# A change to a kernel

A Trainium2 kernel in Tile. Each change is traced through the code before it is run; then its result is given, and at the end why.

## The inputs

From the reference program:

~~~python
D_MODEL = 1024
BATCH = 1
SEQ = 1024
DEPTH = 1
CHUNK = 64
Q_BLOCK = 128
HEAD_DIM = 64
FOX_HEADS = 8
SB_HEADS = 8
FOX_WIDTH = FOX_HEADS * HEAD_DIM
SB_WIDTH = SB_HEADS * HEAD_DIM
MIX_WIDTH = FOX_WIDTH + SB_WIDTH
IN_SPLITS = (FOX_WIDTH, FOX_WIDTH, FOX_WIDTH, FOX_WIDTH, FOX_HEADS,
             SB_WIDTH, SB_WIDTH, SB_WIDTH, SB_WIDTH)
IN_WIDTH = 4 * FOX_WIDTH + FOX_HEADS + 4 * SB_WIDTH
DEEPNORM_ALPHA = (2.0 * DEPTH) ** 0.25
DEEPNORM_BETA = (8.0 * DEPTH) ** -0.25
LN_EPS = 1e-5
kernel_name = "hybrid_fox_stickbreaking_deepnorm_adaln"
_drawn_inputs = setup_inputs
def setup_inputs(seed: int = 0) -> dict:
    key = jax.random.key(seed)
    ks = jax.random.split(key, 16)
    x = jax.random.normal(ks[0], (BATCH, SEQ, D_MODEL), jnp.float32)
    c = jax.random.normal(ks[1], (BATCH, D_MODEL), jnp.float32)
    w_ada = jax.random.normal(ks[2], (DEPTH, D_MODEL, 3 * D_MODEL), jnp.float32) * (0.5 * D_MODEL ** -0.5)
    b_ada = 0.02 * jax.random.normal(ks[3], (DEPTH, 3 * D_MODEL), jnp.float32)
    col_scale = []
    for idx, w in enumerate(IN_SPLITS):
        is_value = idx in (2, 6)
        col_scale.append(jnp.full((w,), DEEPNORM_BETA if is_value else 1.0, jnp.float32))
    col_scale = jnp.concatenate(col_scale)
    w_in = jax.random.normal(ks[4], (DEPTH, D_MODEL, IN_WIDTH), jnp.float32) * (D_MODEL ** -0.5) * col_scale
    b_f = 2.0 + 0.5 * jax.random.normal(ks[5], (DEPTH, FOX_HEADS), jnp.float32)
    w_out = jax.random.normal(ks[6], (DEPTH, MIX_WIDTH, D_MODEL), jnp.float32) * (MIX_WIDTH ** -0.5) * DEEPNORM_BETA
    ln_g = 1.0 + 0.02 * jax.random.normal(ks[7], (DEPTH, D_MODEL), jnp.float32)
    ln_b = 0.02 * jax.random.normal(ks[8], (DEPTH, D_MODEL), jnp.float32)
    return {"x": x, "c": c, "w_ada": w_ada, "b_ada": b_ada, "w_in": w_in, "b_f": b_f,
            "w_out": w_out, "ln_g": ln_g, "ln_b": ln_b}
def setup_inputs(seed=0):
    import zlib
    import numpy as np
    out = dict(_drawn_inputs(seed))
    spreads = {}
    factors = {'b_ada': 8.0, 'b_f': 64.0, 'ln_g': 8.19, 'ln_b': 8.56}
    for name, (base, spread) in spreads.items():
        noise = np.random.default_rng([zlib.crc32(name.encode()), seed]).standard_normal(out[name].shape)
        drawn = base * np.exp(spread * noise) if base else spread * noise
        out[name] = __import__('jax').numpy.asarray(drawn.astype(out[name].dtype))
    for name, factor in factors.items():
        out[name] = (out[name] * factor).astype(out[name].dtype)
    return out
~~~

## The kernel

This version passes the check below. Parts that the changes do not touch are left out, as marked.

~~~python
from contextlib import ExitStack
import concourse.bass as bass
import concourse.tile as tile
from concourse import mybir
from concourse.masks import make_identity
from concourse._compat import with_exitstack
F32 = mybir.dt.float32
F32R = mybir.dt.float32r
F16 = mybir.dt.float16
BF16 = mybir.dt.bfloat16
AF = mybir.ActivationFunctionType
ALU = mybir.AluOpType
P = 128
SEQ = 1024
D = 1024
NB = 8
NPAIR = 8
# ... lines 18 to 23 left out
UP = 2.0 ** 15
FIRST_CROSSED = 2
@with_exitstack
def tile_hybrid_layer(
# ... lines 28 to 36 left out
    w_vf: bass.AP,
    w_v: bass.AP,
# ... lines 39 to 43 left out
):
    nc = tc.nc
    cp = ctx.enter_context(tc.tile_pool(name="const", bufs=1))
    sb = ctx.enter_context(tc.tile_pool(name="sb", bufs=1))
    ps = ctx.enter_context(tc.tile_pool(name="ps", bufs=1, space=bass.MemoryType.PSUM))
    dr = ctx.enter_context(tc.tile_pool(name="dr", bufs=1, space=bass.MemoryType.DRAM))
    def big(tag, bufs, name, dt=F32, shape=None):
        return sb.tile(shape or [P, 1024], dt, tag=tag, bufs=bufs, name=name)
    def att_tile(name, dt=F32):
        return big("att", 6, name, dt)
    def pt_tile(name, dt=F32R, shape=None):
        return big("pt", 3, name, dt, shape or [P, 2, 1024])
    def acc_tile(name):
# ... lines 57 to 66 stand in the diff
    FGATE = 7
    FLOG = 8
    FROW = 16
# ... lines 70 to 75 stand in the diff
            stack.enter_context(tc.issue_after(i.ins))
        return stack
    ident = cp.tile([P, P], F32, tag="ident", name="ident")
    make_identity(nc, ident)
    causal = cp.tile([P, P], F32, tag="causal", name="causal")
# ... lines 81 to 83 left out
    ones = cp.tile([P, 1], F32, tag="ones", name="ones")
    nc.gpsimd.memset(ones, 1.0)
# ... lines 86 to 92 left out
    mhalf = cp.tile([P, 1], F32, tag="mhalf", name="mhalf")
    nc.gpsimd.memset(mhalf, -0.5)
    y_dr = dr.tile([NPAIR, P, SEQ], F32, tag="y_dr", name="y_dr")
    wo_dr = dr.tile([2, NPAIR, P, D], F32, tag="wo_dr", name="wo_dr")
    f_dr = dr.tile([8, SEQ], F32, tag="f_dr", name="f_dr")
    def raw_tile(name):
        return sb.tile([P, 528], F32, tag="wraw", bufs=2, name=name)
    def ring_w(key):
        return [sb.tile([P, 528], F32R, tag=tag, bufs=RING, name=f"{tag}_{key}") for tag in ("whi", "wlo")]
    def fetch_w(key, src, n, scale=None, home=None):
        raw = raw_tile(f"raw_{key}")[:, :n]
        nc.sync.dma_start(raw, src)
        if scale is not None:
            nc.gpsimd.tensor_tensor(raw, raw, scale, op=ALU.mult)
        hi, lo = home or ring_w(key)
        nc.gpsimd.tensor_scalar(hi[:, :n], raw, 1.0, 1.0, op0=ALU.mult, op1=ALU.mult)
        nc.gpsimd.tensor_tensor(lo[:, :n], raw, hi.bitcast(F32)[:, :n], op=ALU.subtract)
        return hi, lo
    def fetch_half(p, m, h):
        return fetch_w(f"{p}_{m}_{h}", w_qkg[p, m, h], 512)
# ... lines 113 to 121 left out
    def load_x(t):
        if t == 6:
            late_x.append(pt_tile("x_67", F32))
        xi = att_tile(f"x_{t}") if t < 6 else late_x[0][:, t - 6, :]
        nc.sync.dma_start(xi, x[t * P:(t + 1) * P, :])
        xt.append(xi)
    def load_ss(kb):
        t = sb.tile([P, 2, D], F32, tag="v", bufs=3, name=f"wss_{kb}")
# ... lines 130 to 133 left out
        wss_sb.append(t)
# ... lines 135 to 143 left out
    nc.gpsimd.tensor_tensor(sc, cm, c_sb, op=ALU.mult)
    sc_all = s_tile("sc_all")
    def busy(n, acc, m=4):
        for _ in range(n):
            nc.tensor.matmul(acc.rearrange("p (a b) -> p a b", a=4)[:, :m, :], ident,
                             ident.rearrange("p (a b) -> p a b", a=1).to_broadcast([P, m, P]),
                             start=True, stop=True)
    busy(WARM[0], sc_all[:, 0, :])
    for kt in range(NB):
        nc.tensor.matmul(sc_all[:, kt // 4, kt % 4 * P:][:, :P], sc[:, kt:kt + 1].to_broadcast([P, P]), ident,
                         start=True, stop=True)
    powed, aggr = [None], [None]
    def ln_finish(st, name):
        mv = sb.tile([P, 2], F32, tag="mv", bufs=3, name=f"mv_{name}")
        aggr[0] = nc.vector.bn_aggr(mv, st)
        rs = sb.tile([P, 2], F32, tag="rs", bufs=3, name=f"rs_{name}")
        nc.gpsimd.tensor_scalar_add(rs[:, 0:1], mv[:, 1:2], EPS)
        powed[0] = nc.gpsimd.tensor_tensor(rs[:, 0:1], rs[:, 0:1], mhalf, op=ALU.pow)
        return mv, rs
    def ln_stats(src, name, behind):
        st = sb.tile([P, 3, 6], F32, tag="st", bufs=3, name=f"st_{name}")[:, :2, :]
        for h, first in enumerate(behind):
            with after(*first):
# ... lines 167 to 170 left out
    modc = cp.tile([P, NB, 2], F32, tag="modc", name="modc")
# ... lines 172 to 181 left out
        return nc.scalar.activation(xs, xs, AF.Identity, scale=rs[:, 0:1], bias=rs[:, 1:2])
# ... lines 183 to 187 left out
    def mod_piece(kb, i, h):
        w = wss_sb[kb][:, i, h * 512:h * 512 + 512]
        so_far, then = ((t[:, kb, i:i + 1] for t in ((bss_sb, modc) if h == 0 else (modc, bss_sb))))
        return nc.vector.tensor_tensor_reduce(out=w, in0=sc_all[:, h, :], in1=w, op0=ALU.mult, op1=ALU.add, scale=1.0,
                                              scalar=so_far, accum_out=then)
    def mod_part(kb, i):
        w = wss_sb[kb][:, i, :].rearrange("p (a b) -> p a b", a=2)
        return nc.vector.tensor_tensor_reduce(out=w, in0=sc_all, in1=w, op0=ALU.mult, op1=ALU.add, scale=1.0,
                                              scalar=bss_sb[:, kb, i:i + 1], accum_out=modc[:, kb, i:i + 1])
# ... lines 197 to 204 left out
    def u_turn(kb, a=0, b=512, tp=None, tiles=None):
        tp = xT[kb, a] = tp or t_tile(f"xT_{kb}_{a}")
        for t in tiles or range(a // P, b // P):
            nc.tensor.transpose(tp[:, t * P - a:t * P - a + P], xt[t][:, kb * P:(kb + 1) * P], ident)
    def u_round(kb, a=0, b=512):
        full = xT[kb, a][:, :b - a]
        m = bss_sb if kb == 1 else modc
        nc.scalar.activation(u_hi[kb][:, a:b], full, AF.Identity, scale=m[:, kb, 0:1], bias=m[:, kb, 1:2])
        return nc.scalar.activation(full, full, AF.Identity, scale=m[:, kb, 0:1], bias=m[:, kb, 1:2])
    def u_split(kb):
        full = raw_tile(f"u_full_{kb}")[:, :512]
        psum = xT.pop((kb, 0))[:, :512]
        s, b = ((bss_sb if kb == 1 else modc)[:, kb, i:i + 1] for i in range(2))
        nc.scalar.activation(u_hi[kb][:, :512], psum, AF.Identity, scale=s, bias=b)
        last = nc.scalar.activation(full, psum, AF.Identity, scale=s, bias=b)
        nc.gpsimd.tensor_tensor(u_lo[kb][:, :512], full, u_hi[kb].bitcast(F32)[:, :512], op=ALU.subtract)
        return last
    def u_rest(kb, a=0, b=512):
        return nc.vector.tensor_tensor(u_lo[kb][:, a:b], xT.pop((kb, a))[:, :b - a],
                                       u_hi[kb].bitcast(F32)[:, a:b], op=ALU.subtract)
    def evac_q(p, ch, acc, qst, heads):
        s = slice(ch * 512, ch * 512 + 512)
        for h in heads:
            r = slice(h * HD, h * HD + HD)
            o = slice((1 - h) * HD, (1 - h) * HD + HD)
            nc.scalar.activation(qst[h][r, s], acc[r, :], AF.Copy, scale=SCALE)
            nc.vector.scalar_tensor_tensor(qst[h][o, s], acc[r, :], SCALE, qst[h].bitcast(F32)[r, s],
                                           op0=ALU.mult, op1=ALU.subtract)
    def evac_k(p, ch, acc, kst, klo, heads):
        s = slice(ch * 512, ch * 512 + 512)
        for h in heads:
# ... lines 236 to 242 left out
            last = nc.vector.tensor_tensor(klo[r, s], acc[r, :], kf[r, s], op=ALU.subtract)
        return first, last
    def evac_g(p, ch, acc, sg):
        s = slice(ch * 512, ch * 512 + 512)
        first = nc.scalar.activation(sg[:, s], acc, AF.Tanh, scale=0.5)
        nc.vector.scalar_tensor_tensor(sg[:, s], sg[:, s], 1.0, acc, op0=ALU.add, op1=ALU.mult)
        return first
    def m_step(acc, tiles, kt, ch):
        hi, lo = tiles[kt // 4]
# ... lines 252 to 258 left out
    def make_q(p):
        qst[p] = [big("q", 4, f"q_{p}_{h}", F32R) for h in range(2)]
    def make_k(p):
        kst[p] = [big("k", 4, f"k_{p}_{h}", F32R) for h in range(2)]
# ... lines 263 to 272 left out
    def gen_m(p, m):
        tiles = fetch_m(p, m)
        yield
        yield
        (make_q, make_k, make_g)[m](p)
        for ch in ((1, 0) if m == 2 and p >= 4 else (0, 1)):
            acc = acc_tile(f"m_{p}_{m}_{ch}")
            for kt in range(NB):
                m_step(acc, tiles, kt, ch)
                if kt == NB - 1:
                    evac_m(p, m, ch, acc)
                yield
    fsb = cp.tile([P, 8, NB], F32, tag="fsb", name="fsb")
    flf = cp.tile([P, 1 + 8 * NB], F32, tag="flf", name="flf")
    nc.gpsimd.memset(flf[:, 0:1], 0.0)
    later = cp.tile([P, 8, NB], F32, tag="later", name="later")
    nc.gpsimd.memset(later, 1.0)
# ... lines 290 to 305 stand in the diff
        yield
# ... lines 307 to 336 stand in the diff
            v_two[g] = sb.tile([P, 2, NB, 256], F16, tag="v", bufs=3, name=f"v_g{g}")
            for i in range(2):
                vt[2 * g + i] = v_two[g][:, i]
            return
        for p in (2 * g, 2 * g + 1):
            vt[p] = sb.tile([P, NB, 256], F32R, tag="v", bufs=3, name=f"v_{p}")
    def v_tile(g, t, acc, quarters):
        n = 264 if g == 1 else 256
        ts_ = slice(t * P, (t + 1) * P)
        for kt in range(NB):
            hi, lo = quarters[kt // 2]
            s = slice((kt % 2) * n, (kt % 2) * n + n)
            nc.tensor.matmul(acc[:, :n], u_hi[kt][:, ts_], hi[:, s], start=(kt == 0), stop=False)
            nc.tensor.matmul(acc[:, :n], u_lo[kt][:, ts_], hi[:, s], start=False, stop=False)
            nc.tensor.matmul(acc[:, :n], u_hi[kt][:, ts_], lo[:, s], start=False, stop=(kt == NB - 1))
# ... lines 352 to 359 stand in the diff
            nc.scalar.activation(v5[:, :, 0::3, :], a5, AF.Copy, scale=up)
            for i in range(2):
                nc.vector.scalar_tensor_tensor(v5[:, i, 1:3, :], a5[:, i], up, v5[:, i, 0::3, :],
                                               op0=ALU.mult, op1=ALU.subtract)
        for i in range(0 if g in v_two else 2):
            v4 = vt[2 * g + i].rearrange("p t (x c) -> p t x c", c=HD)
            a4 = acc[:, i * P:(i + 1) * P].rearrange("p (x c) -> p x c", c=HD)
            v_evacs.append(nc.scalar.copy(v4[:, t, 0::3, :], a4))
            v_evacs.append(nc.vector.tensor_tensor(v4[:, t, 1:3, :], a4, v4.bitcast(F32)[:, t, 0::3, :],
                                                   op=ALU.subtract))
        if g == 1:
            nc.vector.tensor_tensor(fsb[:, :, t], acc[:, 256:264], bf_sb, op=ALU.add)
        yield
    def gen_v(g, quarters=None, tiles=range(NB)):
        n = 264 if g == 1 else 256
        if quarters is None:
            quarters = []
            for h in range(4):
                src = w_vf[h] if g == 1 else w_v[g - (g > 1), h]
                quarters.append(fetch_w(f"v{g}_{h}", src, 2 * n))
        yield
# ... lines 381 to 387 stand in the diff
        ff = fsb.rearrange("p h t -> p (h t)")
        ab = cp.tile([P, 64], F32, tag="fab", name="fab")
        lf = flf[:, 1:]
        nc.vector.scalar_tensor_tensor(ab, ff, -1.0, ff, op0=ALU.mult, op1=ALU.max)
        for _ in range(FGATE):
            yield
        with after(*gates):
            nc.scalar.activation(ab, ab, AF.Sigmoid)
            logs = nc.scalar.activation(ab, ab, AF.Ln)
        with after(logs):
            nc.scalar.activation(cm, c_sb, AF.Sigmoid)
        for _ in range(FLOG):
            yield
        with after(*lows[-1:]):
            nc.vector.scalar_tensor_tensor(lf, ff, 0.0, ab, op0=ALU.min, op1=ALU.add)
        pre = ff
        nc.vector.tensor_tensor_scan(pre, flf[:, 0:64], later.rearrange("p h t -> p (h t)"), initial=0.0,
                                     op0=ALU.add, op1=ALU.mult)
        for _ in range(FROW):
            yield
        scratch = att_tile("fscratch")
        tri, fr = scratch[:, :P], scratch[:64, P:2 * P]
# ... lines 410 to 423 stand in the diff
        yield
    fb = {}
    def load_fb(hh):
        fb[hh] = att_tile(f"fb_{hh}")
        nc.scalar.dma_start(fb[hh], f_dr[hh:hh + 1, :].to_broadcast([P, SEQ]))
# ... lines 429 to 437 left out
    room, room_at, unsent = [], [0], []
    def two_parts(u):
        n = 2 * (u[2] + 1) * P
        if not room or u == ROOMS[len(room)]:
            room.append(sb.tile([P, 4 * SEQ], F16, tag="v", bufs=3, name=f"room_{len(room)}"))
            room_at[0] = 0
        if room_at[0] + n > 4 * SEQ:
            room_at[0] = 0
        two = room[-1][:, room_at[0]:room_at[0] + n]
        room_at[0] += n
        t4 = two.rearrange("p (b x c) -> p b x c", x=2, c=P)
        return two, t4[:, :, 0, :], t4[:, :, 1, :]
    def cross(u, two):
        p, h, i = u
        j, qo = i // 2, (i % 2) * P
# ... lines 453 to 461 stand in the diff
        if p >= 4:
            if not masks:
                masks.append(pv_tile("causal_ps", 1)[:, :P])
                nc.vector.tensor_copy(masks[0], causal)
            f = fb[2 * (p - 4) + h]
            dg = slice(i * P, i * P + P)
            nc.vector.tensor_tensor(f[:, dg], f[:, dg], masks[0], op=ALU.add)
    def att_scores(u, following):
        p, h, i = u
        z = zq.pop(u)
        ke = (i + 1) * P
        ns = 1 if ke <= 512 else 2
        w = ke // ns
# ... lines 475 to 481 stand in the diff
            nc.tensor.matmul(S[:, s, :w], qst[p][h][:, qs], kst[p][h][:, ks], start=True, stop=False)
            nc.tensor.matmul(S[:, s, :w], z, klo[p][:, ks], start=False, stop=True)
        v3 = lambda a: a[:, :ke].rearrange("p (a b) -> p a b", a=ns)
        if p >= 4:
# ... lines 486 to 495 stand in the diff
            nc.vector.reciprocal(l, l)
# ... lines 497 to 506 stand in the diff
            with after(*key_casts):
                for s in halves:
                    nc.scalar.activation(kp[:, s * w:s * w + w], S[:, s, :w], AF.Sigmoid, scale=-1.0)
            key_casts.clear()
            last_act = nc.scalar.activation(v3(be), S[:, :ns, :w], AF.Sigmoid)
            gates[:] = [last_act]
            lo = ke - w
            rv = kp[:, lo:ke][:, ::-1]
            last_dve = nc.vector.tensor_tensor_scan(rv, rv, floor[:, :ke - lo], initial=0.0,
                                                    op0=ALU.mult, op1=ALU.max)
            if lo:
                rv = kp[:, :lo][:, ::-1]
                last_dve = nc.vector.tensor_tensor_scan(rv, rv, floor[:, P:P + 1].to_broadcast([P, lo]),
                                                        initial=kp[:, lo:lo + 1], op0=ALU.mult, op1=ALU.max)
            nc.gpsimd.tensor_tensor(be[:, :ke - 1], be[:, :ke - 1], kp[:, 1:ke], op=ALU.mult)
            nc.gpsimd.memset(be[:, ke - 1:ke], 0.0)
# ... lines 523 to 533 stand in the diff
        a = st_w.pop(u)
        j, qo = i // 2, (i % 2) * P
        for g in range((i // 4) + 1):
            n = min(4, i + 1 - 4 * g)
            if (p, h, j, g) not in st_pt:
                st_pt[p, h, j, g] = pt_tile(f"pt_{p}_{h}_{j}_{g}", F32R, [P, 2, 4, 256])
            hi, lo = (st_pt[p, h, j, g][:, x] for x in range(2))
            tp = t_tile(f"T_{p}_{h}_{i}_{g}")
            for b in range(n):
                kb = 4 * g + b
                nc.tensor.transpose(tp[:, b * P:(b + 1) * P], a[:, kb * P:(kb + 1) * P], ident)
            t3 = tp[:, :n * P].rearrange("p (a b) -> p a b", a=n)
            nc.scalar.copy(hi[:, :n, qo:qo + P], t3)
            lows[:] = [nc.vector.tensor_tensor(lo[:, :n, qo:qo + P], t3, hi.bitcast(F32)[:, :n, qo:qo + P],
# ... lines 548 to 554 stand in the diff
        if p >= FIRST_CROSSED:
            pt = st_pt[p, h, j]
            for kb in range(last + 1):
                q0 = P if kb == last else 0
                for x_ in range(2):
                    nc.tensor.matmul(acc[:, q0:256], vt[p][:, kb, h * P:(h + 1) * P], pt[:, 2 * kb + x_, q0:],
                                     start=(kb == 0 and x_ == 0), stop=(kb == last and x_ == 1))
            if p < 4:
                summed.append((acc, p, h, j))
# ... lines 564 to 567 left out
        for kb in range(last + 1):
            pt = st_pt[p, h, j, kb // 4][:, :, kb % 4]
            q0 = P if kb == last else 0
            nc.tensor.matmul(acc2[:, :, q0:], vt[p][:, kb, h * P:(h + 1) * P], pt[:, :, q0:],
                             start=(kb == 0), stop=(kb == last))
        if p < 4:
            summed.append((acc, p, h, j))
        else:
            att_sum(acc, p, h, j)
    def att_sum(acc, p, h, j):
        r = slice(h * HD, h * HD + HD)
        o = slice((1 - h) * HD, (1 - h) * HD + HD)
        qs = slice(j * 256, j * 256 + 256)
        ty = sb.tile([P, 512], F32, tag="ty", bufs=2, name=f"ty_{p}_{h}_{j}")
        tm, yt = ty[:, :256], ty[:, 256:]
        if p >= FIRST_CROSSED:
            cs = v_down[p // 2]
            nc.scalar.activation(tm[r, :], acc[o, :256], AF.Copy, scale=cs[o, 0:1])
            nc.vector.scalar_tensor_tensor(yt[r, :], acc[r, :256], cs[r, 0:1], tm[r, :], op0=ALU.mult, op1=ALU.add)
        else:
            nc.scalar.copy(tm[r, :], acc[o, :256])
            nc.vector.tensor_tensor(yt[r, :], acc[r, :256], tm[r, :], op=ALU.add)
            nc.vector.tensor_tensor(yt[r, :], acc[r, 256:], yt[r, :], op=ALU.add)
        nc.gpsimd.tensor_tensor(yt[r, :], yt[r, :], sgt[p][r, qs], op=ALU.mult)
        if p == NPAIR - 1:
            if not y_last:
                y_last.extend([big("sg", 2, "y7h", F32R), big("kl", 2, "y7l", F32R)])
            yh, yl = y_last
# ... lines 596 to 611 stand in the diff
    acc0 = [t_tile("st_q0"), acc_tile("st_k0"), acc_tile("st_g0"), pv_tile("st_q1"), pv_tile("st_k1", 1)]
    raw_w, split, split_at, used, early_w = {}, {}, {}, [0], []
    raws = []
    def start_raw(n):
        if used[0] % 2 == 0:
            raws.append(big("qk"[len(raws) // 4], 4, f"raws_{len(raws)}"))
# ... lines 618 to 620 left out
    def load_w4(kb, n=1):
        raw = start_raw(n).rearrange("p (m c) -> p m c", m=NW)
        src = w_qkg.rearrange("p m h k c -> (p m) h k c")[0:NW, kb // 4, :, kb % 4 * P:(kb % 4 + n) * P]
        nc.sync.dma_start(raw, src.rearrange("m k c -> k m c"))
        for d in range(n):
            raw_w["k", kb + d] = raw[:, :, d * P:(d + 1) * P]
    def load_w1(h, raw=None):
        raw = start_raw(1) if raw is None else raw
        nc.sync.dma_start(raw, w_qkg[START[NW][0], START[NW][1], h])
        raw_w["h", h] = raw.rearrange("p (m c) -> p m c", m=4)
    def start_split(key):
        if key[0] == "h" or key[1] < 3:
            hi, lo = ring_w("st" + key[0] + str(key[1]))
        else:
            if key[1] == 3:
                early_w.append(pt_tile("hw_34"))
            elif key[1] == 5:
                early_w.append(pt_tile("hw_56"))
# ... lines 639 to 642 left out
        split_at[key] = (in_turn(nc.vector.tensor_copy, h3, raw_w[key]) if key == ("k", 1)
                         else nc.scalar.copy(h3, raw_w[key]),
                         nc.gpsimd.tensor_tensor(l3, raw_w[key], h3.bitcast(F32), op=ALU.subtract))
    def start_steps(ns, accs, kb, a=0, b=512, parts=(0, 1), ends=None):
        first, last = ends or (kb == 0, kb == NB - 1)
        s = slice(a, b)
        w = {}
        for n in ns:
            hi, lo = split[("k", kb) if n < NW else ("h", kb // 4)]
            at = n if n < NW else kb % 4
            w[n] = hi[:, at * P:at * P + P], lo[:, at * P:at * P + P]
        if 0 in parts:
            for i in range(2):
                for n in ns:
                    nc.tensor.matmul(accs[n], w[n][i], u_hi[kb][:, s], start=(first and i == 0), stop=False)
        if 1 in parts:
            for n in ns:
                nc.tensor.matmul(accs[n], w[n][0], u_lo[kb][:, s], start=False, stop=last)
# ... lines 661 to 685 left out
    with after(rounded):
# ... lines 687 to 695 left out
    v0_w, v0_raw = {}, {}
    spare = big("sg", 2, "v0_w2", F32R)
    v0_home = {2: (spare[:, :512], spare[:, 512:]),
               3: [sb.tile([P, 512], F32R, tag="ty", bufs=2, name=f"v0_w3_{x}") for x in range(2)]}
    def v0_load(n):
        if n == 0:
            home = sb.tile([P, 4, 512], F32R, tag="v", bufs=3, name="v0_home")
            v0_home.update({m: (home[:, 2 * m], home[:, 2 * m + 1]) for m in range(2)})
        v0_raw[n] = start_raw(1)
        nc.sync.dma_start(v0_raw[n], w_v[0, n])
    def v0_split(n):
        hi, lo = v0_w[n] = v0_home[n]
        nc.scalar.copy(hi, v0_raw[n])
        nc.gpsimd.tensor_tensor(lo, v0_raw[n], hi.bitcast(F32), op=ALU.subtract)
    for kb in range(NB):
        last = kb == NB - 1
# ... lines 712 to 728 left out
        else:
            parts = range(2 if kb + 2 < NB else 0)
            mod_terms(kb + 2, parts[:1])
            rest = in_turn(u_rest, kb + 1)
# ... lines 733 to 775 left out
    def gate_term(kt, h):
# ... lines 777 to 779 left out
        else:
            nc.vector.scalar_tensor_tensor(gate[:, s], wg[kt][:, s], sc[:, kt:kt + 1], gate[:, s],
                                           op0=ALU.mult, op1=ALU.add)
    def gen_gate():
        b = att_tile("bg")
        nc.sync.dma_start(b, b_gate.to_broadcast([P, D]))
        for _ in range(GATE):
            yield
        parts = []
        for h in range(2):
            s = slice(h * 512, h * 512 + 512)
            hi, lo = (t[:, :512] for t in ring_w(f"gate_{h}"))
            nc.gpsimd.tensor_scalar(hi, gate[:, s], 1.0, 1.0, op0=ALU.mult, op1=ALU.mult)
            nc.gpsimd.tensor_tensor(lo, gate[:, s], hi.bitcast(F32), op=ALU.subtract)
            parts.append((hi, lo))
            for _ in range(4):
                yield
        for h in range(2):
            s = slice(h * 512, h * 512 + 512)
            gp = t_tile(f"gate_{h}")
            for i, part in enumerate(parts[h]):
                nc.tensor.matmul(gp, half.to_broadcast([P, P]), part, start=(i == 0), stop=(i == 1))
            nc.vector.scalar_tensor_tensor(gate[:, s], b[:, s], 0.5, gp, op0=ALU.mult, op1=ALU.add)
            yield
            yield
# ... lines 805 to 808 left out
    late_acc = s_tile("st_late")
    def v_first(t, acc):
        for _ in v_tile(0, t, acc, v0_w):
            pass
    v_first(0, late_acc[:, 0, :])
    norm_stats(7, (v_evacs[1], aggr[0]), (v_evacs[3],))
    with after(*v_evacs):
        for t in (5, 6, 7):
            norm_x(t)
    v_first(1, t_tile("v_0_1"))
# ... lines 819 to 821 left out
    with after(*late_round(0)):
        gated = evac_m(*START[2], 0, acc0[2])
    with after(gated):
        rounded = late_round(1)
    v_first(3, acc_tile("v_0_3"))
    acc1 = [late_acc[:, 0, :], late_acc[:, 1, :], acc_tile("st_g0b")]
    evacs = [(3, 0), (3, 1), (4, 0), (4, 1)]
    for kb in range(NB):
# ... lines 830 to 832 left out
        if kb < NB - 1:
            with after(rounded[1]):
# ... lines 835 to 838 left out
        if kb < len(evacs):
            n, h = evacs[kb]
            with after(*rounded):
                evac_m(*START[n], 0, acc0[n], (h,))
    v0_w.update((n, fetch_w(f"v0_{n}b", w_v[0, n], 512)) for n in (2, 3))
    held = att_tile("st_held")
    first = nc.scalar.copy(held[:, :512], acc1[0])
    last = nc.vector.tensor_copy(held[:, 512:], acc1[1])
    with after(first, last):
        evac_m(*START[2], 1, acc1[2])
    with after(last):
# ... lines 850 to 854 left out
    def gen_rest():
        accs = {n: acc_tile(f"st_{n}b") for n in (3, 4)}
        order_of = {3: (3, 4, 5, 6, 7, 0, 1, 2), 4: range(NB)}
        for n in (3, 4):
            for j, kb in enumerate(order_of[n]):
                start_steps((n,), accs, kb, 512, 1024, ends=(j == 0, j == NB - 1))
                if j == NB - 1:
                    evac_m(*START[n], 1, accs[n])
                yield
    bf_sb = cp.tile([P, 8], F32, tag="bf", name="bf_sb")
    nc.sync.dma_start(bf_sb, b_f.to_broadcast([P, 8]))
    start_order.__exit__(None, None, None)
    wo = {}
    def load_wo(pr):
        hi = big(f"u{pr}", 1, f"woh_{pr}", F32R)
        lo = big(f"v{pr}", 1, f"wol_{pr}", F32R)
        nc.sync.dma_start(hi.bitcast(F32), wo_dr[0, pr])
        nc.sync.dma_start(lo.bitcast(F32), wo_dr[1, pr])
        wo[pr] = (hi, lo)
    def gen_split_out():
        for pr in range(NPAIR):
            for h in range(2):
# ... lines 877 to 884 stand in the diff
    def load_ln():
        lgb[0] = sb.tile([P, 2, D], F32, tag="v", bufs=3, name="lngb")
        nc.sync.dma_start(lgb[0][:, 0, :], ln_g.to_broadcast([P, D]))
        nc.sync.dma_start(lgb[0][:, 1, :], ln_b.to_broadcast([P, D]))
    y_t = {}
    def load_y(t):
        ts_ = slice(t * P, (t + 1) * P)
        for p0, n in ((0, 4), (4, 3)):
            raw = raw_tile(f"yr_{t}_{p0}")[:, :n * P]
            nc.sync.dma_start(raw.rearrange("p (a q) -> p a q", q=P),
                              y_dr[p0:p0 + n, :, ts_].rearrange("a p q -> p a q"))
            hi, lo = y_t[t, p0 // 4] = ring_w(f"y_{t}_{p0}")
            nc.gpsimd.tensor_scalar(hi[:, :n * P], raw, 1.0, 1.0, op0=ALU.mult, op1=ALU.mult)
            nc.gpsimd.tensor_tensor(lo[:, :n * P], raw, hi.bitcast(F32)[:, :n * P], op=ALU.subtract)
    o_acc = {}
    OUT_ORDER = (6, 7, 4, 5, 2, 3, 0, 1)
    def groups(t):
# ... lines 902 to 908 stand in the diff
        else:
            yh, yl = (v[:, pr % 4 * P:][:, :P] for v in y_t[t, pr // 4])
        hi, lo = wo[pr]
        s = slice(*groups(t)[h])
        acc = acc[:, :s.stop - s.start]
        nc.tensor.matmul(acc, yh, hi[:, s], start=(pr == 0), stop=False)
        nc.tensor.matmul(acc, yl, hi[:, s], start=False, stop=False)
        nc.tensor.matmul(acc, yh, lo[:, s], start=False, stop=(pr == NPAIR - 1))
    res = {}
    def o_half(t, h):
# ... lines 919 to 921 left out
        if h == 0:
            xr = big("k", 4, f"xr_{t}")
            nc.sync.dma_start(xr, x[ts_, :])
            res[t] = (att_tile(f"r_{t}"), xr, sb.tile([P, 3, 6], F32, tag="st", bufs=3, name=f"st_b{t}")[:, :ng, :])
        r, xr, st = res[t]
        last = t == OUT_ORDER[-1]
        acc = o_acc[t, h][:, :s.stop - s.start]
        to = acc if last else r[:, s]
        nc.vector.scalar_tensor_tensor(to, xr[:, s], ALPHA, acc, op0=ALU.mult, op1=ALU.add)
        nc.vector.bn_stats(st[:, h, :], to)
        if h == ng - 1:
            mv, rs = ln_finish(st, f"b{t}")
            cuts = [slice(*g) for g in groups(t)]
            mid = [o_acc[t, j][:, :c.stop - c.start] if last else r[:, c] for j, c in enumerate(cuts)]
            def first(j):
                nc.vector.scalar_tensor_tensor(mid[j], mid[j], mv[:, 0:1], lgb[0][:, 0, cuts[j]],
                                               op0=ALU.subtract, op1=ALU.mult)
            def second(c, m):
                nc.vector.scalar_tensor_tensor(r[:, c], m, rs[:, 0:1], lgb[0][:, 1, c], op0=ALU.mult, op1=ALU.add)
            def shared(c, m):
                nc.scalar.activation(r[:, c], m, AF.Copy, scale=rs[:, 0:1])
                nc.gpsimd.tensor_tensor(r[:, c], r[:, c], lgb[0][:, 1, c], op=ALU.add)
            if not last:
# ... lines 945 to 961 left out
            rest = slice(cuts[1].start, c.stop)
            nc.sync.dma_start(out[ts_, rest], r[:, rest])
    def gen_out_first(t):
        for h in range(2):
            for pr in range(NPAIR - 1):
                o_step(t, h, pr)
                yield
    def gen_out_last(t):
        for h in range(2):
            o_step(t, h, NPAIR - 1)
            o_half(t, h)
            yield
    def gen_out(t):
        for h in range(len(groups(t))):
            for pr in range(NPAIR):
                o_step(t, h, pr)
                if pr == NPAIR - 1:
                    o_half(t, h)
                yield
    def gen_last_g(p):
        tiles = fetch_m(p, 2)
        yield
        yield
        make_g(p)
        accs = {ch: acc_tile(f"m_{p}_2_{ch}") for ch in (1, 0)}
        for n in range(NB):
            for kt, ch in ([(0, 1 - n), (1, 1 - n)] if n < 2 else [(n, 1), (n, 0)]):
                m_step(accs[ch], tiles, kt, ch)
            if n == NB - 1:
                for ch in (1, 0):
                    evac_m(p, 2, ch, accs[ch])
            load_wo(n)
# ... lines 994 to 1000 stand in the diff
        beside(chain([gen_m(4, 2), gen_m(5, 0), gen_m(5, 1), gen_m(5, 2),
                      gen_m(6, 0), gen_m(6, 1), gen_v(3), gen_m(6, 2),
                      gen_m(7, 0), gen_m(7, 1)]), gen_split_out()),
        gen_last_g(7),
    ])
# ... lines 1006 to 1013 stand in the diff
    G7 = 6
    HELD = {4: (1, 1), 5: (0, 0), 6: (1, 0), 10: (0, 1)}
    FIRST_UNITS = 5
    YLOAD = (6, 9, 12, 14, 16)
    done = [0]
    def fill(want):
        while done[0] < want:
            done[0] += 1
            next(fillers, None)
# ... lines 1023 to 1034 stand in the diff
        if p == 0:
            size[:FIRST_UNITS] = [1.5 * w for w in size[:FIRST_UNITS]]
        if p == NPAIR - 1:
            size = [1] * G7 + [0] * (16 - G7)
        for w in size:
            for _ in range(2):
                want.append(want[-1] + FILL[p] * w / (2 * sum(size)))
    want += [want[-1]] * 16
    due = {}
    for k, u in enumerate(units):
        due.setdefault(k + (LAG if u[0] < FIRST_CROSSED else LAG_CROSSED), []).append(u)
    seen = set()
    ready = []
    LAST = 16 * (NPAIR - 1)
# ... lines 1049 to 1054 stand in the diff
            else:
                while ready:
                    att_pv(*ready.pop(0))
            seen.add(u)
            if (u[0], u[1], u[2] ^ 1) in seen:
                ready.append((u[0], u[1], u[2] // 2))
                if u[0] >= FIRST_CROSSED:
                    att_pv(*ready.pop(0))
    def scores_turn(k):
        if k < len(units):
# ... lines 1065 to 1067 left out
            if k == 0:
                att_query(units[0])
            issued = att_scores(units[k], units[k + 1] if k + 1 < len(units) else None)
            if k == 16 * 4 - 1:
                att_causal(units[k + 1])
            if k in HELD:
                m, h = HELD[k]
                with after(*issued):
                    evac_m(0, m, 1, held[:, m * 512:(m + 1) * 512], (h,))
            with after(*(issued or ())):
                while summed:
                    att_sum(*summed.pop(0))
# ... lines 1080 to 1086 stand in the diff
            weights_turn(k)
            scores_turn(k)
        else:
# ... lines 1090 to 1096 stand in the diff
                next(tail, None)
        if k == LAST:
            load_y(6)
            load_ln()
        for i, d in enumerate(YLOAD):
# ... lines 1102 to 1105 left out
    for _ in tail:
        pass
    pe_order.__exit__(None, None, None)
_OUTS = [((1024, 1024), 'float32')]
def _layout(i):
# ... lines 1111 to 1114 left out
    a['c_t'] = np.asarray(i['c']).reshape(8, 128).T
# ... lines 1116 to 1130 left out
    a['w_vf'] = quarter(np.concatenate([v[1], w_in[:, 2048:2056]], 1))
    a['w_v'] = np.stack([quarter(v[g]) for g in (0, 2, 3)], 0)
# ... lines 1133 to 1137 left out
def kernel(**inputs):
# ... lines 1139 to 1145 left out
    for name, v in _layout(inputs).items():
        a = _np.ascontiguousarray(v)
        arrays[f"in_{name}_dram"] = a
        args.append(nc.dram_tensor(f"in_{name}_dram", a.shape, _mybir.dt.from_np(a.dtype), kind="ExternalInput").ap())
    for i, (shape, dtype) in enumerate(_OUTS):
        dt = _mybir.dt.from_np(_np.dtype(dtype))
        args.append(nc.dram_tensor(f"out_{i}_dram", shape, dt, kind="ExternalOutput").ap())
# ... lines 1153 to 1156 left out
~~~

## The check

Each version is built for the chip and then run in the instruction-level simulator with its race detector on. The run must end, and the outputs must be finite and agree with the reference within bounds. A version can fail by a data race, a semaphore race, a deadlock, NaN or inf, wrong values, a read of memory that it has not written, or a refusal by the build. The simulator fills memory that was never written with NaN and refuses most reads of bytes that still belong to an earlier tile. Tile gives a tile its slot at its first write; tiles of one tag take their slots in the order in which the code first writes them, while other ready work may be reordered; a deadlock over slots is found when the kernel is built. The race detector takes semaphore waits and drains, with what follows from them, as order. Queue order serves between TensorE's matmuls and transposes, except in the row-tile case below; on another engine it does not order a compute instruction's write after an earlier compute instruction's read, whatever the distance. It also counts as data races, when nothing orders them, two engines on one PSUM bank and 32-partition quadrant, reads included; two matmuls from different row tiles of one tiling mode into one bank and quadrant; and two Pool instructions in which different Q7 cores both read or both write the same 16 partitions, the cores being counted from each operand's start partition. A wait on an engine's compute instruction covers its earlier compute instructions. Most reads of SBUF or PSUM bytes last written under another tensor's name are refused, padding included.

## Change 1, to the kernel above

~~~diff
--- before.py
+++ after.py
@@ -57,10 +57,15 @@
         return ps.tile([P, 512], F32, tag="acc", bufs=2, name=name)
     def pv_tile(name, which=0):
         return ps.tile([P, 512], F32, tag=f"pv{which}", bufs=1, name=name)
+    t_pair, t_turn, s_turn = [], [0], [0]
     def t_tile(name):
-        return ps.tile([P, 512], F32, tag="T", bufs=2, name=name)
-    def s_tile(name):
-        return ps.tile([P, 2, 512], F32, tag="S", bufs=1, name=name)
+        if not t_pair:
+            t_pair.append(ps.tile([P, 2, 512], F32, tag="T", bufs=1, name="t_pair"))
+        t_turn[0] += 1
+        return t_pair[0][:, t_turn[0] % 2, :]
+    def s_tile(name, one_of=1):
+        s_turn[0] += one_of - 1
+        return ps.tile([P, 2, 512], F32, tag="ST"[s_turn[0] % 2], bufs=1, name=name)
     RING = 5
     WARM = (4, 1, 1, 1, 1)
     NORM_ON = {6: nc.vector, 7: nc.vector}
@@ -70,6 +75,7 @@
     GATE = 20
     SPACE = 10
     BEHIND = 1
+    NORM_SPACE = 3
     def after(*instructions):
         stack = ExitStack()
         for i in instructions:
@@ -290,16 +296,23 @@
     nc.gpsimd.memset(later[:, :, 0:1], 0.0)
     v_evacs = []
     v_up, v_down, v_two = {}, {}, {}
-    def range_of_u():
+    def gen_ranges():
         nc.gpsimd.tensor_copy(modc[:, 1, :], bss_sb[:, 1, :])
         m2 = rng[:, 0:2]
         nc.vector.tensor_reduce(out=m2, in_=modc.rearrange("p k i -> p i k"), op=ALU.max,
                                 axis=mybir.AxisListType.X, apply_absolute_value=True)
         nc.vector.tensor_tensor(rng[:, 2:3], m2[:, 0:1], m2[:, 1:2], op=ALU.add)
-        yield
-        yield
-        yield
-        yield
+        fr = modc.rearrange("p k i -> p (k i)")[:, :12]
+        for g in range(1, 4):
+            n = 528 if g == 1 else 512
+            for h in range(4):
+                raw = raw_tile(f"n{g}_{h}")[:, :n]
+                nc.sync.dma_start(raw, w_vf[h] if g == 1 else w_v[g - 1, h])
+                at = 4 * g - 4 + h
+                nc.vector.tensor_tensor_reduce(out=raw, in0=raw, in1=raw, op0=ALU.mult, op1=ALU.add, scale=1.0,
+                                               scalar=0.0, accum_out=fr[:, at:at + 1])
+                for _ in range(NORM_SPACE):
+                    yield
         row = t_tile("u_row")[0:1, :P]
         nc.tensor.transpose(row, rng[:, 2:3], ident)
         nc.vector.tensor_reduce(out=rng[0:1, 3:4], in_=row, op=ALU.max, axis=mybir.AxisListType.X)
@@ -307,30 +320,22 @@
         yield
         yield
         yield
-        top = t_tile("u_top")[:, 0:1]
-        nc.tensor.matmul(top, ones[0:1, :].to_broadcast([1, P]), rng[0:1, 3:4], start=True, stop=True)
-        nc.vector.tensor_scalar(rng[:, 4:5], top, 1.0e-30, None, op0=ALU.max)
-        nc.vector.reciprocal(rng[:, 4:5], rng[:, 4:5])
-    def squares(g, quarters):
-        n = 528 if g == 1 else 512
-        fr = rng[:, 5:9]
-        for h, (hi, lo) in enumerate(quarters):
-            hf = hi.bitcast(F32)[:, :n]
-            sq = v_two[g].rearrange("p i t c -> p (i t c)").bitcast(BF16)[:, -n:]
-            nc.vector.tensor_tensor_reduce(out=sq, in0=hf, in1=hf, op0=ALU.mult, op1=ALU.add, scale=1.0,
-                                           scalar=0.0, accum_out=fr[:, h:h + 1])
-    def range_of_v(g):
-        fp = t_tile(f"v_range_{g}")[:, :4]
-        nc.tensor.matmul(fp, ones.to_broadcast([P, P]), rng[:, 5:9], start=True, stop=True)
-        up, down = (rng[:, c:c + 1] for c in (7 + 2 * g, 8 + 2 * g))
-        nc.vector.tensor_reduce(out=up, in_=fp, op=ALU.add, axis=mybir.AxisListType.X)
+        ps_r = t_tile("ranges")
+        nc.tensor.matmul(ps_r[:, 0:1], ones[0:1, :].to_broadcast([1, P]), rng[0:1, 3:4], start=True, stop=True)
+        nc.tensor.matmul(ps_r[:, 4:16], ones.to_broadcast([P, P]), fr, start=True, stop=True)
+        top = rng[:, 4:5]
+        nc.vector.tensor_scalar(top, ps_r[:, 0:1], 1.0e-30, None, op0=ALU.max)
+        nc.vector.reciprocal(top, top)
+        up, down = rng[:, 5:8], rng[:, 8:11]
+        nc.vector.tensor_reduce(out=up, in_=ps_r[:, 4:16].rearrange("p (g h) -> p g h", h=4), op=ALU.add,
+                                axis=mybir.AxisListType.X)
         nc.vector.tensor_scalar(up, up, 1.0e-30, None, op0=ALU.max)
-        nc.gpsimd.tensor_tensor(up, up, mhalf, op=ALU.pow)
-        nc.gpsimd.tensor_tensor(up, up, rng[:, 4:5], op=ALU.mult)
-        nc.vector.tensor_scalar(up, up, 900.0, None, op0=ALU.mult)
+        nc.gpsimd.tensor_tensor(up, up, mhalf.to_broadcast([P, 3]), op=ALU.pow)
+        nc.gpsimd.tensor_scalar(up, up, top, 900.0, op0=ALU.mult, op1=ALU.mult)
         nc.vector.reciprocal(down, up)
         nc.vector.tensor_scalar(down, down, 1.0 / UP, None, op0=ALU.mult)
-        v_up[g], v_down[g] = up, down
+        for g in range(1, 4):
+            v_up[g], v_down[g] = up[:, g - 1:g], down[:, g - 1:g]
     rng = bss_sb.rearrange("p k i -> p (k i)")
     def make_v(g):
         if 2 * g >= FIRST_CROSSED:
@@ -352,8 +357,6 @@
             if kt in (1, 3, 5):
                 yield
         if g in v_two:
-            if t == 0:
-                range_of_v(g)
             v5 = v_two[g][:, :, t].rearrange("p i (x c) -> p i x c", c=HD)
             a5 = acc[:, :256].rearrange("p (i x c) -> p i x c", i=2, c=HD)
             up = v_up[g][:, 0:1]
@@ -381,7 +384,6 @@
         yield
         if g:
             make_v(g)
-            squares(g, quarters)
         for t in tiles:
             yield from v_tile(g, t, acc_tile(f"v_{g}_{t}"), quarters)
     def gen_forget():
@@ -410,14 +412,15 @@
         nc.gpsimd.memset(tri, 1.0)
         nc.gpsimd.affine_select(out=tri, in_=tri, pattern=[[1, P]], base=0,
                                 channel_multiplier=-1, compare_op=ALU.is_ge, fill=0.0)
-        fp = t_tile("fcum")[:, :64]
+        f_ps = s_tile("f_ps", 2)
+        fp = f_ps[:, 0, :64]
         nc.tensor.matmul(fp, tri, lf, start=True, stop=False)
         nc.tensor.matmul(fp, ones.to_broadcast([P, P]), pre, start=False, stop=True)
         fc = cp.tile([P, 64], F32, tag="fab", name="fc")
         nc.scalar.activation(fc, fp, AF.Copy, scale=-1.0)
         yield
         yield
-        ft = t_tile("frow")[:64, :P]
+        ft = f_ps[:64, 1, :P]
         nc.tensor.transpose(ft, fc, ident)
         nc.scalar.copy(fr, ft)
         nc.sync.dma_start(f_dr.rearrange("h (t p) -> (h t) p", p=P), fr)
@@ -453,9 +456,16 @@
         if (p, h, j) not in st_pt:
             st_pt[p, h, j] = pt_tile(f"pt_{p}_{h}_{j}", F16, [P, 2 * NB, 256])
         unsent.append((st_pt[p, h, j][:, :2 * i + 2, qo:qo + P], two))
-    def send():
+    owed, sent, stores = [], [], []
+    def pay(*last):
+        while owed:
+            owed.pop(0)(*last)
+    def send(k):
         while unsent:
-            nc.sync.dma_start(*unsent.pop(0), transpose=True)
+            sent[:] = [nc.sync.dma_start(*unsent.pop(0), transpose=True)]
+        while stores and stores[0][0] < k:
+            with after(*sent):
+                nc.sync.dma_start(*stores.pop(0)[1:])
     masks, scaled, lows, gates = [], [], [], []
     def att_causal(u):
         p, h, i = u
@@ -475,7 +485,7 @@
         qs = slice(i * P, i * P + P)
         if p >= 4:
             f = fb[2 * (p - 4) + h]
-        S = s_tile(f"S_{p}_{h}_{i}")
+        S = s_tile(f"S_{p}_{h}_{i}", 1 if p < FIRST_CROSSED else 2)
         halves = range(ns) if p >= 4 else range(ns)[::-1]
         for s in halves:
             ks = slice(s * w, s * w + w)
@@ -486,10 +496,11 @@
             a = att_tile(f"a_{p}_{h}_{i}")
             nm = sb.tile([P, 1], F32, tag="nm", bufs=4, name=f"nm_{p}_{h}_{i}")
             l = sb.tile([P, 1], F32, tag="l", bufs=4, name=f"l_{p}_{h}_{i}")
-            with after(*lows[:1]):
-                nc.vector.tensor_tensor_reduce(out=v3(a), in0=S[:, :ns, :w], in1=v3(f),
+            with after(*lows):
+                reduced = nc.vector.tensor_tensor_reduce(out=v3(a), in0=S[:, :ns, :w], in1=v3(f),
                                                op0=ALU.add, op1=ALU.min, scale=-1.0, scalar=BIG,
                                                accum_out=nm)
+            pay(reduced)
             if following:
                 att_causal(following)
             nc.scalar.activation(a[:, :ke], a[:, :ke], AF.Exp, scale=-1.0, bias=nm, accum_out=l)
@@ -497,10 +508,12 @@
             nc.vector.tensor_scalar(l, l, UP, None, op0=ALU.mult)
             two, hi, lo = two_parts(u)
             ab = a[:, :ke].rearrange("p (b c) -> p b c", c=P)
-            scaled[:] = [*scaled[-3:], nc.gpsimd.tensor_scalar(hi, ab, l, 1.0, op0=ALU.mult, op1=ALU.mult)]
-            lows[:] = [*lows[-2:],
-                       nc.vector.scalar_tensor_tensor(lo, ab, l, hi, op0=ALU.mult, op1=ALU.subtract)]
-            cross(u, two)
+            scaled[:] = [*scaled[-3:], nc.scalar.activation(hi, ab, AF.Copy, scale=l)]
+            def rest(last):
+                with after(last):
+                    lows[:] = [nc.vector.scalar_tensor_tensor(lo, ab, l, hi, op0=ALU.mult, op1=ALU.subtract)]
+                cross(u, two)
+            owed.append(rest)
         else:
             kp = att_tile(f"kp_{p}_{h}_{i}")
             be = att_tile(f"be_{p}_{h}_{i}")
@@ -523,11 +536,16 @@
             if p < FIRST_CROSSED:
                 st_w[u] = be
             else:
-                two, hi, lo = two_parts(u)
                 bb = be[:, :ke].rearrange("p (b c) -> p b c", c=P)
-                nc.scalar.activation(hi, bb, AF.Copy, scale=UP)
-                lows[:] = [nc.vector.scalar_tensor_tensor(lo, bb, UP, hi, op0=ALU.mult, op1=ALU.subtract)]
-                cross(u, two)
+                def rest(last, act=None):
+                    two, hi, lo = two_parts(u)
+                    with after(*[act] if act else ()):
+                        nc.scalar.activation(hi, bb, AF.Copy, scale=UP)
+                    with after(last):
+                        lows[:] = [nc.vector.scalar_tensor_tensor(lo, bb, UP, hi, op0=ALU.mult, op1=ALU.subtract)]
+                    cross(u, two)
+                pay(last_dve, last_act)
+                owed.append(rest)
             return last_act, last_dve
     def att_transpose(u, between=()):
         p, h, i = u
@@ -548,7 +566,7 @@
                                                op=ALU.subtract)]
             while between:
                 att_pv(*between.pop(0))
-    y_last, summed = [], []
+    y_last, summed, now = [], [], [0]
     def att_pv(p, h, j):
         acc = pv_tile(f"pv_{p}_{h}_{j}")
         last = 2 * j + 1
@@ -596,16 +614,21 @@
             nc.scalar.copy(yh[r, qs], yt[r, :])
             nc.gpsimd.tensor_tensor(yl[r, qs], yt[r, :], yh.bitcast(F32)[r, qs], op=ALU.subtract)
         else:
-            nc.sync.dma_start(y_dr[p, r, qs], yt[r, :])
+            if p < FIRST_CROSSED:
+                nc.sync.dma_start(y_dr[p, r, qs], yt[r, :])
+            else:
+                stores.append((now[0], y_dr[p, r, qs], yt[r, :]))
     def chain(gens):
         for g in gens:
             yield from g
-    def beside(main, side):
+    def beside(main, *sides):
         for x_ in main:
-            next(side, None)
+            for side in sides:
+                next(side, None)
             yield
-        for _ in side:
-            pass
+        for side in sides:
+            for _ in side:
+                pass
     START = ((0, 0), (0, 1), (0, 2), (1, 0), (1, 1))
     NW = 4
     xt_early = t_tile("xT_early")
@@ -877,8 +900,8 @@
                 s = slice(h * 512, h * 512 + 512)
                 with after(*scaled[BEHIND:BEHIND + 1]):
                     hi, lo = fetch_w(f"o{pr}_{h}", w_out[pr * P:(pr + 1) * P, s], 512, gate[:, s])
-                nc.sync.dma_start(wo_dr[0, pr, :, s], hi.bitcast(F32)[:, :512])
-                nc.sync.dma_start(wo_dr[1, pr, :, s], lo.bitcast(F32)[:, :512])
+                stores.append((now[0] - 1, wo_dr[0, pr, :, s], hi.bitcast(F32)[:, :512]))
+                stores.append((now[0] - 1, wo_dr[1, pr, :, s], lo.bitcast(F32)[:, :512]))
                 for _ in range(SPACE):
                     yield
     lgb = {}
@@ -902,7 +925,7 @@
         return ((0, 512), (512, 768), (768, 1024)) if t == OUT_ORDER[-1] else ((0, 512), (512, 1024))
     def o_step(t, h, pr):
         if pr == 0:
-            o_acc[t, h] = (t_tile if h == 2 else acc_tile)(f"o_{t}_{h}")
+            o_acc[t, h] = s_tile(f"o_{t}_{h}", 2)[:, 0, :] if h == 2 else acc_tile(f"o_{t}_{h}")
         acc = o_acc[t, h]
         if pr == NPAIR - 1:
             yh, yl = (v[:, t * P:(t + 1) * P] for v in y_last)
@@ -994,7 +1017,7 @@
             yield
             yield
     fillers = chain([
-        beside(chain([gen_rest(), gen_v(0, v0_w, range(4, NB)), gen_m(1, 2)]), chain([gen_gate(), range_of_u()])),
+        beside(chain([gen_rest(), gen_v(0, v0_w, range(4, NB)), gen_m(1, 2)]), gen_gate(), gen_ranges()),
         gen_m(2, 0), gen_m(2, 1), gen_v(1),
         beside(chain([gen_m(2, 2), gen_m(3, 0), gen_m(3, 1), gen_m(3, 2)]), gen_forget()),
         gen_m(4, 0), gen_m(4, 1), gen_v(2),
@@ -1006,8 +1029,7 @@
     FILL = (52, 72, 68, 68, 72, 72, 58, 16)
     LEAD = 2
     LAG = 2
-    LAG_CROSSED = 4
-    ROOMS = ((FIRST_CROSSED, 0, 0), (6, 0, 7), None)
+    LAG_CROSSED = 5
     W0 = 100.0
     OUT0 = 4
     TAIL = (2, 2, 2, 2, 2, 2, 4, 4, 4, 4, 8)
@@ -1023,12 +1045,15 @@
     def order(p):
         if p == 0:
             return [(p, h, i + d) for i in (0, 4) for h in range(2) for d in range(4)]
+        if p < FIRST_CROSSED:
+            return [(p, h, i) for h in range(2) for i in range(NB)]
         if p < 4:
-            return [(p, h, i) for h in range(2) for i in range(NB)]
+            return [(p, h, i + d) for h in range(2) for i in (0, 6, 2, 4) for d in range(2)]
         if p < NPAIR - 1:
-            return [(p, h, i) for h in range(2) for i in reversed(range(NB))]
+            return [(p, h, i + d) for h in range(2) for i in (6, 0, 4, 2) for d in (1, 0)]
         return [(p, h, i + d) for i in reversed(range(0, NB, 2)) for h in range(2) for d in (1, 0)]
     units = [u for p in range(NPAIR) for u in order(p)]
+    ROOMS = (order(FIRST_CROSSED)[0], order(6)[0], None)
     want = [0.0]
     for p in range(NPAIR):
         size = [W0 + u[2] + 1 for u in order(p)]
@@ -1049,6 +1074,9 @@
     tail = chain([gen_out_first(6), gen_out_last(6)] + [gen_out(t) for t in OUT_ORDER[1:]])
     fill(4)
     def weights_turn(k):
+        now[0] = k
+        if k >= len(units):
+            pay(*lows)
         for u in due.get(k, ()):
             if u[0] < FIRST_CROSSED:
                 att_transpose(u, ready)
@@ -1080,7 +1108,7 @@
             if k + 1 < len(units):
                 att_query(units[k + 1])
             p, h, i = units[k]
-            if 4 <= p < NPAIR - 1 and i == 0:
+            if 4 <= p < NPAIR - 1 and units[k + 1][:2] != (p, h):
                 load_fb(2 * (p - 4) + h + 2)
     for k in range(len(units) + LAG_CROSSED):
         if k < 16 * 4:
@@ -1090,7 +1118,7 @@
             scores_turn(k)
             fill(want[2 * k + LEAD + 1])
             weights_turn(k)
-        send()
+        send(k)
         fill(want[2 * k + LEAD + 2])
         if k >= LAST + OUT0:
             for _ in range(TAIL[min(k - LAST - OUT0, len(TAIL) - 1)]):
~~~

### Trace

1. The hunks, in order.
- `t_tile`: tag `T` becomes one cached tile `t_pair` [P,2,512], bufs 1, halves in turn. `s_tile` gains `one_of` and picks tag `S` or `T`.
- `NORM_SPACE = 3`.
- `gen_ranges` replaces `range_of_u`, `squares`, `range_of_v`; touches `wraw`, `fr` in `modc`, `rng` columns 0 to 10, `t_pair`.
- The `range_of_v` and `squares` calls go.
- `gen_forget` uses `s_tile("f_ps", 2)`, banks 0 and 1.
- `send(k)`, `pay`, `owed`, `stores`: deferred work and DMAs.
- Scores take `S` or `T` for p ≥ 2; `hi` moves to ScalarE; `lo` and `cross` run one unit later.
- `y_dr` and `wo_dr` stores are deferred.
- `beside` takes several sides; `o_acc` for h == 2 comes from `s_tile`.
- `LAG_CROSSED = 5`, new `order`, `ROOMS`, `load_fb` condition, final `pay`.

2. PSUM space: `acc` 2 banks, `pv0` 1, `pv1` 1, `T` 2, `S` 2, total 8, as before.

3. Aliasing inside `t_pair`. Is a half handed out again while its content is live? With one tile, a wrong turn overwrites rather than waits. Printed uses with lasting content: `xt_early`, `xT[kb, a]`, `acc0[0] = t_tile("st_q0")`, `v_first(1, t_tile("v_0_1"))`. Under the old pool, a short-lived tile could cycle through one slot while `st_q0` held the other; now halves alternate strictly per call. `xt_early` is call 1 (half 1), `st_q0` call 2 (half 0). `u_turn` takes `tp or t_tile(...)`; if it called `t_tile` twice during the kb loop, call 4 would land on `st_q0`. The `tp=` parameter allows reuse of `xt_early`, but the calls (lines 661 to 775) are left out. Undecided. `tp` in `att_transpose`, `gp`, `row` and `ps_r` are each written and read with no yield between.

4. Release of `t_pair`. The next `T` tile needs every `t_pair` access to precede it. `s_turn` stays 0 through p < 2. Unit k=32 calls `s_tile(..., 2)`, `s_turn` 1, tag `T`. Units 30 and 31 (p=1) are due at `k + LAG` = 32 and 33, and `att_transpose` calls `t_tile`, which returns the cached `t_pair`. For k < 64 the order is `weights_turn(k)` then `scores_turn(k)`. So k=32 transposes unit 30, then writes `S_2_0_0` on tag `T`; k=33 transposes unit 31 into `t_pair` afterwards.

5. Does that close a cycle? `S_2_0_0` waits for the release of `t_pair`, which depends on the transposes of unit 31 and their copies. Their inputs are `be` of unit 31 and `pt` tiles, none derived from unit 32. Other ready work may be reordered, so data alone gives no cycle. A cycle needs a forced TensorE order: `pe_order.__exit__` at the end shows such a context, opened in lines left out. Its name suggests matmuls kept in code order, under which transposes of 31 follow the scores of 32, which wait for the slot: a deadlock at build.

6. Parity check on step 4. `gen_forget` also bumps `s_turn`. It starts after fillers of p=0 (52) and within p=1 (72). Yields: `gen_m` 2+16 = 18; `gen_v` 1+8·4 = 33. First `beside`: 16+(1+16)+18 = 51; `gen_m(2,0)`, `gen_m(2,1)`, `gen_v(1)`: 69, total 120. `FILL` gives 52+72 = 124 with `fill(4)` inside; forget starts near 120 and `f_ps` comes after 7+8+16 = 31 yields, near 151, about k=38. So parity at k=32 is unaffected as printed.

7. The hidden lines 1065 to 1067 stand at the head of `scores_turn`, where `pe_order` may be entered for a given k, or the parity be otherwise unaffected. If `pe_order` opens later than k=33, the scheduler places transposes of 31 before scores of 32. Without it, indirect cycles: transposes of 31 need `pt_1_1_3_0/1`, created at unit 30, already written at k=32. ScalarE copies carry no `after`. VectorE `lo` of transposes carries none either. No printed line closes the cycle. Scores of 33 (tag `S`) are free; slot order in `att` has `kp_33` after `kp_32`, and unit 31's release needs neither.

8. `gen_ranges` length: 36+4 yields and the tail, 41 steps against 51 main steps; `v_up` is set long before `gen_v(1)`. `fr` overwrites `modc` columns 0 to 11 after the reduce into `m2`; the `u_round` readers lie in the start phase, and Tile tracks the write after read. `rng` has 16 columns; 5:8 and 8:11 fit. Index `w_v[g - 1, h]` matches `g - (g > 1)` for g = 2, 3. `at` runs 0 to 11. The second matmul's `start=True` clears bits only; the Trainium skill, PSUM — Partial Sum Buffer, states that data stay readable, so column 0 survives. The GpSimd operands are SBUF, start partition 0.

9. Deferred `rest`. Unit k's `cross` runs in scores of k+1, sent at `send(k+1)`; PV due at k+5. At p=3→4, `pay(reduced)` calls `rest(last)` with `act=None`: legal. First crossed unit: `owed` empty. Last unit 127: `pay(*lows)` at k=128 passes one element; loop runs to 132 = 127+5. In the softmax branch `two_parts` is eager: unit 64 allocates before `pay`? No, `pay(reduced)` precedes `two_parts(u)`, so order holds. Room wrap: sizes for p=4 are 2048, 1792 (to 3840), 512 wraps to 0, overwriting unit 64's region. Unit 64 crossed in scores 65, sent at `send(65)`; the overwrite is at 66. Then 256 (768), 1536 (2304), 1280 (3584), 1024 wraps to 0..1024; the preceding unit sits at 2304..3584, 768 next to 1792, then 2048 to 3840, 1792 wraps to 0..1792 while the previous sits at 1792..3840: disjoint. For p=7: 2048, 1792, wrap 2048 (0..2048) against previous 2048..3840: disjoint. For p=2: 256, 512, 1792, then 2048 wraps over 768..2560, but allocation is itself deferred, after the previous send.

10. Deferred stores. `ty` has bufs 2; a later tile waits for the store, traced later on the sync queue, and Tile orders by dependency. `load_y(6)` at k=112 reads `y_dr[4:7]` columns 768:896. For p=6, h=1, units 104 and 105 cover j=3: PV at 110, stored at `send(111)`. The `YLOAD` 6 load falls at 118; the last p=6 pair (110, 111) has PV at 116, store at 117. `wo_dr` stores carry `now[0]-1` and leave at the next `send`; the last comes after about 160 of 177 steps, ahead of `load_wo`.

11. Forecast. The arithmetic, rooms and stores close. The one printed hazard is steps 4 and 5: tag `T`, bufs 1, is claimed at k=32 while `t_pair` is still written at k=33. It deadlocks only under a forced TensorE order whose extent is unseen, and step 3 is likewise open. On the printed lines no cycle is shown; the riskiest access, unit 31's transpose into `t_pair`, is closed by its inputs `st_w.pop(u)` not depending on unit 32. A pass is forecast, with a build deadlock the main alternative.

Verdict before the run: it passes the check (chance of passing: 57 in 100).

### Result

The version deadlocked.

~~~text
DeadlockException: Deadlock detected!
Tile causal_ps_3866 (needed by I-3867, InstTensorCopy from kernel.py::475) is waiting for a slot of tag 'pv1' of pool 'ps' (bufs=1); all of that tag's slots are held by floor_861.
Tile raw_3_2_1_2948 (needed by I-2949, InstDMACopy from kernel.py::110) is waiting for a slot of tag 'wraw' of pool 'sb' (bufs=2); all of that tag's slots are held by raw_3_1_1_2769, raw_3_2_0_2942.
Tile whi_3_1_1_2771 (needed by I-2773, InstTensorScalarPtr from kernel.py::114) is waiting for a slot of tag 'whi' of pool 'sb' (bufs=5); all of that tag's slots are held by whi_2_2_0_2390, whi_2_2_1_2396, whi_3_0_0_2572, whi_3_0_1_2578, whi_3_1_0_2765.
Tile S_2_0_0_2464 (needed by I-2465, InstMatmult from kernel.py::492) is waiting for a slot of tag 'T' of pool 'ps' (bufs=1); all of that tag's slots are held by t_pair_147.
If the tiles on a line above must be live at the same time, raise bufs= for their tag or give some of them another tag.
  line 1181, in kernel: with _tile.TileContext(nc, schedule_with_timeline_sim=True) as tc:
~~~

## Trying a fix

Steps 4 and 5 found the deadlock: S_2_0_0 claims tag 'T' at k=32 while unit 31 transposes into t_pair at k=33. Raising s_turn before picking the tag caused it. The patch also mends step 9's room count: unit 64 lies at 1536..3584, unit 65 at 0..1792.

~~~diff
--- before.py
+++ after.py
@@ -59,12 +59,15 @@
         return ps.tile([P, 512], F32, tag=f"pv{which}", bufs=1, name=name)
     t_pair, t_turn, s_turn = [], [0], [0]
-    def t_tile(name):
+    def t_tile(name, early=False):
         if not t_pair:
             t_pair.append(ps.tile([P, 2, 512], F32, tag="T", bufs=1, name="t_pair"))
+        if early:
+            return t_pair[0][:, 1, :]
         t_turn[0] += 1
         return t_pair[0][:, t_turn[0] % 2, :]
     def s_tile(name, one_of=1):
+        tag = "ST"[s_turn[0] % 2]
         s_turn[0] += one_of - 1
-        return ps.tile([P, 2, 512], F32, tag="ST"[s_turn[0] % 2], bufs=1, name=name)
+        return ps.tile([P, 2, 512], F32, tag=tag, bufs=1, name=name)
     RING = 5
     WARM = (4, 1, 1, 1, 1)
@@ -210,5 +213,5 @@
     xT = {}
     def u_turn(kb, a=0, b=512, tp=None, tiles=None):
-        tp = xT[kb, a] = tp or t_tile(f"xT_{kb}_{a}")
+        tp = xT[kb, a] = tp or t_tile(f"xT_{kb}_{a}", a < 512)
         for t in tiles or range(a // P, b // P):
             nc.tensor.transpose(tp[:, t * P - a:t * P - a + P], xt[t][:, kb * P:(kb + 1) * P], ident)
@@ -446,4 +449,6 @@
             room_at[0] = 0
         if room_at[0] + n > 4 * SEQ:
+            while unsent:
+                sent[:] = [nc.sync.dma_start(*unsent.pop(0), transpose=True)]
             room_at[0] = 0
         two = room[-1][:, room_at[0]:room_at[0] + n]
~~~

Unit 32 now takes 'S' and unit 33 'T', after unit 31's transposes in code; f_ps comes near k=38. Transposes of the first 512 columns stay away from st_q0, and a wrapping room sends the previous unit before its bytes are rewritten. PSUM stays at eight banks. Late transposes and other left-out uses of t_pair remain open, as does a wait added to ScalarE by the early send, so a pass is only somewhat likelier than not. Chance of passing: 60 in 100.

The patched version passed the check.

The run bears out that moving the tag choice before the increment of `s_turn` cures the deadlock for the check; the patched version was not run on a chip. The three hunks ran together, so none was tested alone; only the first changes which tile claims tag `T`. Keeping the early transposes in half 1 guesses at left-out calls of `u_turn`. The early send puts each wrapping unit's writes behind the previous unit's DMA where they share bytes.

## Why change 1 failed

The Tile rule decides the case: a slot comes free only after its tile's last access, so a one-slot tag must not be claimed, in an order that is kept, ahead of its holder's remaining work. Likely `pe_order`, whose opening is left out, keeps that order. Before the change the scores always used tag `S`, and each `t_tile` call made a separate tile in a tag with bufs 2.

On a chip. The build stops while the instructions are being ordered, so no program exists and nothing reaches a chip.

The trace in hindsight. Step 5 had the fault, "a deadlock at build" under a forced TensorE order. Step 7's "No printed line closes the cycle" holds for the printed lines; step 11 erred in taking the access as closed on data edges alone, as if the scheduler would move the transposes ahead. The printed `pe_order.__exit__(None, None, None)` after the loop and `LAG = 2` pointed the other way.

Steps 6, 8 and 10 miscount. `gen_v` yields twice before its tiles, so a full one takes 2+8·4 = 34 steps. The first `beside` therefore has 52 main steps, where steps 6 and 8 have 51, and `gen_forget` starts after 52+70 = 122 steps. In step 10 the main side is nine `gen_m` and one `gen_v`, 162+34 = 196 steps and not 177, and the last `fetch_w` of `gen_split_out` falls in its step 151. `f_ps` still comes well after k=33, and the `wo_dr` stores still come ahead of `load_wo`.

Step 9 is wrong to start p=4 at column 0, and with it step 11's claim that the rooms close: `ROOMS` opens a new room after the first only at `order(6)[0]`, so `room_at` runs on from p=2. Unit 64 then lies at 1536..3584 and unit 65 at 0..1792, and unit 65's `hi` is written over the first 128 of the 256 shared columns before unit 64's DMA in code, not at 66 as step 9 has it. That overlap is not the cause of the deadlock. The patched version sends the earlier unit before a wrap.

To carry over. When a change makes a long-lived cached tile share a `bufs=1` tag with later tiles, find the loop index of the cached tile's last access, lags included, and check that nothing, such as a data dependence, a wait for another slot or an engine order that is kept, puts it after the first write of the next tile of that tag. Coming earlier in code order is enough.
